# A change to a kernel

A Trainium2 kernel in raw Bass. Each change is traced through the code before it is run; then its result is given, and at the end why.

## The inputs

From the reference program:

~~~python
D_MODEL = 1024
BATCH = 1
SEQ = 128
DEPTH = 1
DEC_BATCH = 1
DEC_SEQ = 512
PAST_LEN = 128
GRID_W = 64
HEAD_DIM = 64
N_Q_HEADS = 8
N_KV_HEADS = 2
GROUP = N_Q_HEADS // N_KV_HEADS
ATTN_WIDTH = N_Q_HEADS * HEAD_DIM
KV_WIDTH = N_KV_HEADS * HEAD_DIM
RG_WIDTH = D_MODEL - ATTN_WIDTH
RG_BLOCKS = 8
RG_BLOCK = RG_WIDTH // RG_BLOCKS
CONV_W = 4
C_LRU = 8.0
N_EXPERTS = 16
CAP_FACTOR = 2
D_EXPERT = 1024
Q_BLOCK = 128
ROPE_THETA = 10000.0
NORM_EPS = 1e-6
ALPHA = (2.0 * DEPTH) ** 0.25
BETA = (8.0 * DEPTH) ** -0.25
IN_WIDTH = ATTN_WIDTH + 2 * KV_WIDTH + 2 * RG_WIDTH
kernel_name = "hybrid_gqa_rglru_ec_moe_diffusion_step"
_drawn_inputs = setup_inputs
def setup_inputs(seed: int = 0) -> dict:
    key = jax.random.key(seed)
    ks = jax.random.split(key, 32)
    nrm = lambda k, s, sc: jax.random.normal(k, s, jnp.float32) * sc
    D = D_MODEL
    u = jax.random.uniform(ks[15], (DEPTH, 2, RG_WIDTH), jnp.float32, 0.9, 0.999)
    s = u ** (1.0 / C_LRU)
    rg_lambda = jnp.log(s) - jnp.log1p(-s)
    return {
        'x_prompt': nrm(ks[0], (BATCH, SEQ, D), 1.0),
        'x_sample': nrm(ks[1], (DEC_BATCH, DEC_SEQ, D), 1.0),
        'cache_k': nrm(ks[2], (DEC_BATCH, DEPTH, PAST_LEN, N_KV_HEADS, HEAD_DIM), 1.0),
        'cache_v': nrm(ks[3], (DEC_BATCH, DEPTH, PAST_LEN, N_KV_HEADS, HEAD_DIM), 1.0),
        'state_h': nrm(ks[4], (DEC_BATCH, DEPTH, 2, RG_WIDTH), 0.5),
        'c': nrm(ks[5], (DEC_BATCH, D), 1.0),
        'c_ctx': nrm(ks[6], (D,), 1.0),
        'w_mod': nrm(ks[7], (DEPTH, D, 6 * D), D ** -0.5),
        'b_mod': nrm(ks[8], (DEPTH, 6 * D), 0.02),
        'w_in': nrm(ks[9], (DEPTH, D, IN_WIDTH), D ** -0.5),
        'q_norm_g': 1.0 + nrm(ks[10], (DEPTH, HEAD_DIM), 0.02),
        'k_norm_g': 1.0 + nrm(ks[11], (DEPTH, HEAD_DIM), 0.02),
        'conv_w': nrm(ks[12], (DEPTH, CONV_W, RG_WIDTH), CONV_W ** -0.5),
        'conv_b': nrm(ks[13], (DEPTH, RG_WIDTH), 0.02),
        'w_rg_a': nrm(ks[14], (DEPTH, 2, RG_BLOCKS, RG_BLOCK, RG_BLOCK), RG_BLOCK ** -0.5),
        'b_rg_a': nrm(ks[16], (DEPTH, 2, RG_WIDTH), 0.02),
        'w_rg_x': nrm(ks[17], (DEPTH, 2, RG_BLOCKS, RG_BLOCK, RG_BLOCK), RG_BLOCK ** -0.5),
        'b_rg_x': nrm(ks[18], (DEPTH, 2, RG_WIDTH), 0.02),
        'rg_lambda': rg_lambda,
        'w_out': nrm(ks[19], (DEPTH, D, D), BETA * D ** -0.5),
        'ln1_g': 1.0 + nrm(ks[20], (DEPTH, D), 0.02),
        'ln1_b': nrm(ks[21], (DEPTH, D), 0.02),
        'w_router': nrm(ks[22], (DEPTH, D, N_EXPERTS), D ** -0.5),
        'w_gate_up': nrm(ks[23], (DEPTH, N_EXPERTS, D, 2 * D_EXPERT), D ** -0.5),
        'w_down': nrm(ks[24], (DEPTH, N_EXPERTS, D_EXPERT, D), BETA * D_EXPERT ** -0.5),
        'ln2_g': 1.0 + nrm(ks[25], (DEPTH, D), 0.02),
        'ln2_b': nrm(ks[26], (DEPTH, D), 0.02),
    }
def setup_inputs(seed=0):
    import zlib
    import numpy as np
    out = dict(_drawn_inputs(seed))
    spreads = {}
    factors = {'cache_k': 7.295,
     'cache_v': 7.531,
     'q_norm_g': 8.0,
     'k_norm_g': 7.863,
     'b_rg_a': 21.993,
     'b_rg_x': 6.879,
     'ln2_b': 2.803}
    for name, (base, spread) in spreads.items():
        noise = np.random.default_rng([zlib.crc32(name.encode()), seed]).standard_normal(out[name].shape)
        drawn = base * np.exp(spread * noise) if base else spread * noise
        out[name] = __import__('jax').numpy.asarray(drawn.astype(out[name].dtype))
    for name, factor in factors.items():
        out[name] = (out[name] * factor).astype(out[name].dtype)
    return out
~~~

## The kernel

This version passes the check below. Parts that the changes do not touch are left out, as marked.

~~~python
from contextlib import ExitStack
import numpy as np
import concourse.bass as bass
from concourse import mybir
F32 = mybir.dt.float32
F32R = mybir.dt.float32r
U32 = mybir.dt.uint32
ALU = mybir.AluOpType
ACT = mybir.ActivationFunctionType
AX = mybir.AxisListType
P = 128
D = 1024
KC = D // P
N_S, N_P = 512, 128
NT = N_S + N_P
HN = NT // 2
CH = NT // P
PC = CH - 1
# ... lines 19 to 23 left out
RJ = RG // P
NE, CAP_S, CAP_P = 16, 64, 16
SL = CAP_S + CAP_P
# ... lines 27 to 34 left out
H2 = D // 2
D4 = D // 4
# ... lines 37 to 39 left out
def expert_order():
    order = []
    for e in range(NE + 1):
        if e < NE:
            order += [("gu", e, k) for k in range(KC)]
        if e:
            order += [("dn", e - 1, m) for m in range(KC // 2)]
    return order
ORDER = expert_order()
GU0 = {e: ORDER.index(("gu", e, 0)) for e in range(NE)}
# ... lines 50 to 56 stand in the diff
R_BANK = (6, 4, 6, 4, 6, 4, 6, 4)
FIRST = 3
N_F = FIRST * P
H_SEQ = (0, 1, 2, 3, 4, 5, 6, 8, 9, 7) + tuple(range(10, 16))
WARM = (12, 5, 8, 3, 12)
WARM_TOP = (13, 76, 12)
LAST_CUTS = ((0, 512, 0), (512, 768, 512), (768, 1024, 1536))
SCAN_AT = {3: (0, 1), 5: (2,), 6: (3,)}
RG_SUM_AT = {7: 0, 8: 1, 9: 2, 10: 3}
RG_HI_AT = {8: 0, 9: 1, 10: 2, 11: 3}
RG_LO_AT = {10: (0,), 11: (1,), 12: (2,), 13: (3,)}
W_HI_AT = {10: 0, 11: 1, 12: 2, 13: 3, 14: 4, 15: 5}
W_LO_AT = {14: 0, 15: 1}
K_OUT = (0, 1, 2, 4, 5, 6, 7, 3)
MOD4_AT = (2, 2, 2, 2, 3, 3, 3, 3)
FIN_BANK, FIN_ACT, FIN_ADD = (4, 2, 6, 0, 4), 3, 2
OUT_ORDER = (PC,) + tuple(range(PC))
N_HOLD = 8
# ... lines 75 to 83 stand in the diff
    return 2 * u + 2 * ((u + PC - 1) // PC)
def quarters(row):
    return row.rearrange("a (h n) -> (a h) n", h=4)
def build(nc, t):
    with ExitStack() as ctx:
        _build(nc, ctx, t)
def _build(nc, ctx, t):
    def sem(name):
        return ctx.enter_context(nc.semaphore(name))
# ... lines 93 to 98 left out
    Fz = Ez + 40960
    assert Fz + 40960 <= nc.sbuf_usable_end
    small = [base]
    def at(name, shape, off, dt=F32):
        return nc.alloc_sbuf_tensor_at(name, shape, dt, offset=off)
# ... lines 104 to 112 left out
    ident = consts[:, 0:P]
# ... lines 114 to 139 left out
    idx_u = tile("idx_u", [SL, NE], U32)
# ... lines 141 to 148 left out
    tsel = tile("tsel", [CAP_S, 4, NE])
    ring = at("ring", [P, RING, 1024], Bz)
    xt = at("xt", [P, CH, D], Cz)
# ... lines 152 to 163 left out
    b_row, m_row = at("b_row", [P, D4], Dz + 3 * B10), at("m_row", [P, D4], Fz + 39936)
# ... lines 165 to 167 left out
    qT = at("qT", [P, 4, NT], Fz)
    kT = at("kT", [P, NKV, NT + PAST], Fz + 10240)
    V = at("V", [P, 6, KVW], Fz + 16384)
    Z = Fz + 19456
    rows, grow, ones = at("rows", [P, P], Fz + 2048), at("grow", [1, P], Fz + 2560), at("ones", [1, P], Fz + 3072)
    m_rowA = [at(f"m_rowA{n}", [P, P], Fz + 512 * n) for n in range(4)]
    xnT = at("xnT", [P, KC, NT], Fz + 5120)
# ... lines 175 to 187 left out
    h2 = [at("h2_0", [P, D], Fz), at("h2_1", [P, D], Fz + 4096)]
    h2T = at("h2T", [P, KC, P], Fz + 8192)
    G1 = [at("G1s", [P, D], Fz + 12288), at("G1p", [P, D], Fz + 16384)]
    ln1g = at("ln1g", [P, D], Fz + 20480)
    ln1b = at("ln1b", [P, D], Fz + 24576)
    sc2 = [at("sc2s", [P, D], Fz + 16384), at("sc2p", [P, D], Fz + 28672)]
    sh2 = [at("sh2s", [P, D], Fz + 32768), at("sh2p", [P, D], Fz + 36864)]
    b5_row = at("b5_row", [P, D4], Fz + 36864)
# ... lines 196 to 202 stand in the diff
    y_odd, y_sum = at("y_odd", [SL, D], Fz + 20480), at("y_sum", [SL, D], Fz + 24576)
    XF_SLOT = (GU0[NE - 1] + 3) % NSLOT
    assert XF_SLOT + 3 <= N_LOW
    xf = at("xf", [P, CH, D], Dz + 8192 * XF_SLOT)
    iota = at("iota", [SL, NT], Fz)
    hot = [at("hot0", [SL, P], Fz + 8192, F32R), at("hot1", [SL, NT], Fz + 4096, F32R)]
    yh = [at("yh0", [SL, D], Bz + 24576, F32R), at("yh1", [SL, D], Dz + 8192 * XF_SLOT + 20480, F32R)]
    yl = [at("yl0", [SL, D], Bz + 28672, F32R), at("yl1", [SL, D], Fz + 28672, F32R)]
    ln2g = at("ln2g", [P, D], Fz + 32768)
    ln2b = at("ln2b", [P, D], Fz + 36864)
    G2 = at("G2", [SL, D], Cz)
    ysc = [at("ysc0", [SL, D], Cz + 4096), at("ysc1", [SL, D], Cz + 8192)]
    gate_s, gate_p = at("gate_s", [P, H2], Cz + 12288), at("gate_p", [64, H2], Cz + 14336)
    h_s, h_p = at("h_s", [P, H2], Cz + 16384), at("h_p", [64, H2], Cz + 18432)
    PS = ctx.enter_context(nc.psum_tensor("PS", [P, 4096], F32))
    def bank(b, lo=0, hi=512, rows=P):
        return PS[0:rows, 512 * b + lo:512 * b + hi]
    rt_w = t["w_router"][0].rearrange("(k p) e -> p k e", p=P)
# ... lines 221 to 228 stand in the diff
    y_s = t["y_sample"][0].rearrange("(c p) d -> p c d", p=P)
    x_s = t["x_sample"][0].rearrange("(c p) d -> p c d", p=P)
    rows_in, more_in, cols_ok, misc_in = sem("rows_in"), sem("more_in"), sem("cols_ok"), sem("misc_in")
    x_in = [sem(f"x_in{c}") for c in range(CH)]
    w_qkv_in = [sem(f"w_qkv_in{m}") for m in range(4)]
    landed = [sem(f"landed{s}") for s in range(RING // 2)]
    cache_in = sem("cache_in")
    rows_t, zeroed, ct_ok = sem("rows_t"), sem("zeroed"), sem("ct_ok")
# ... lines 237 to 247 left out
    brow_in, mod_row = sem("brow_in"), sem("mod_row")
# ... lines 249 to 255 left out
    out_ps, out_free, g1_in, var2_ok, std2_ok, y2_ok, acc_ok = (
        sem("out_ps"), sem("out_free"), [sem("g1s_in"), sem("g1p_in")], sem("var2_ok"), sem("std2_ok"), sem("y2_ok"),
        sem("acc_ok"))
    mod2_in, sc2_in, h_ok, h_out = sem("mod2_in"), sem("sc2_in"), sem("h_ok"), [sem("h_out0"), sem("h_out1")]
    x2_t, h2_ok, lg_ps, lmax_ok, lexp_ok, aff_ok, aff_t = (sem("x2_t"), sem("h2_ok"), sem("lg_ps"), sem("lmax_ok"),
                                                           sem("lexp_ok"), sem("aff_ok"), sem("aff_t"))
    top_ok, top_t, slot_ok = sem("top_ok"), sem("top_t"), sem("slot_ok")
    gathered, x_t = [sem("gathered0"), sem("gathered1")], sem("x_t")
# ... lines 264 to 271 stand in the diff
    ln2_in, var3_ok, std3_ok, y_out, pool_out = (
        sem("ln2_in"), sem("var3_ok"), sem("std3_ok"), sem("y_out"), sem("pool_out"))
    stored = sem("stored")
    dve_seq, pool_seq = sem("dve_seq"), sem("pool_seq")
    def landed_wait(eng, unit):
        eng.wait_ge(landed[unit % 4], 16 * (unit // 4 + 1))
    U_R, U_MB, U_O, U_G = 8, 12, 24, 28
    def row_home(n):
# ... lines 280 to 290 left out
    def _(sp):
        sp.dma_start(rows[R_C:R_CTX, :], t["c"][0].rearrange("(r p) -> r p", p=P)).then_inc(rows_in, 16)
        sp.dma_start(consts[:], t["consts"][:, 0:P + 256]).then_inc(rows_in, 16)
        def stream(u, dst, src):
            v = u - 4
            if v >= U_O:
                sp.wait_ge(split_lo, 32)
            elif v >= U_MB:
                sp.wait_ge(mod_used, 16 + 2 * (v - U_MB + 1))
            elif v >= U_R:
                sp.wait_ge(split_lo, 16 + 2 * (v - U_R + 1))
            elif v >= 0:
                sp.wait_ge(mod_used, 2 * (v + 1))
            sp.dma_start(dst, src).then_inc(landed[u % 4], 16)
        def slots(u, w=1024):
            return ring[:, 2 * (u % 4):2 * (u % 4) + 2, 0:w]
        def x_load(c):
            src = x_s[:, c, :] if c < PC else t["x_prompt"][0]
            sp.dma_start(xt[:, c, :], src).then_inc(x_in[c], 16)
        for c in range(FIRST):
            x_load(c)
        for hf in range(2):
# ... lines 313 to 315 left out
            for m in range(2 * hf, 2 * hf + 2):
                sp.dma_start(w_qkv[:, 2 * m:2 * m + 2, 0:QKV], w_in_v[:, 2 * m:2 * m + 2, 0:QKV]).then_inc(w_qkv_in[m], 16)
# ... lines 318 to 320 left out
        sp.dma_start(w_rt[:], rt_w).then_inc(misc_in, 16)
# ... lines 322 to 327 left out
        sp.wait_ge(y2_ok, 1)
        for m in range(4):
            stream(U_G + m, slots(U_G + m), w_mod_v[:, 2 * m:2 * m + 2, 5, :])
        sp.wait_ge(out_ps, 2 * CH + 1)
        for n, (kind, e, k) in enumerate(ORDER):
            s = n % NSLOT
            if n == N_HOLD:
                sp.wait_ge(gathered[0], 16)
            if n == N_LOW:
                sp.wait_ge(mod_used, 6 * KC)
            if n >= NSLOT:
                sp.wait_ge(W_used, n - NSLOT + 1)
# ... lines 340 to 348 stand in the diff
        for c in range(CH):
            if c == 1:
                sp.wait_ge(scattered, 16 * (NE - 1))
            sp.dma_start(xf[:, c, :], acc_dram[c * P:(c + 1) * P, :]).then_inc(acc_in[c], 16)
        for c in range(FIN_ADD, CH):
            sp.wait_ge(y_out, c + 1 - FIN_ADD)
            sp.dma_start(y_s[:, c, :] if c < PC else t["y_prompt"][0], xf[:, c, :]).then_inc(acc_in[c], 16)
        for c in range(FIN_ADD, CH):
            sp.wait_ge(acc_in[c], 32)
    @block.gpsimd
    def _(pool):
        seq = [0]
        def link(ins):
            seq[0] += 1
            ins.then_inc(pool_seq, 1)
            pool.wait_ge(pool_seq, seq[0])
# ... lines 365 to 371 left out
        pool.memset(cT[:], 0.0).then_inc(zeroed, 1)
        link(pool.memset(mhalf[:], -0.5))
        pool.memset(ones[:], 1.0).then_inc(zeroed, 1)
# ... lines 375 to 397 left out
        def bias_row(m):
            for row in range(2):
                pool.dma_start(b_row[row:P:MG, :], quarters(t["b_mod"][:, (m + 2) * D:(m + 3) * D])).then_inc(brow_in, 16)
        def store_row(m):
            pool.wait_ge(mod_row, m + 1)
# ... lines 403 to 405 left out
        pool.wait_ge(mod_row, 1)
        bias_row(1)
        store_row(0)
        pool.wait_ge(mod_row, 2)
# ... lines 410 to 419 left out
        for dst, src, done in ((G1[1], mods_dram[0, 1], g1_in[1]), (ln1g, t["ln1_g"][0], ln1_in), (ln1b, t["ln1_b"][0], ln1_in),
# ... lines 421 to 424 left out
            pool.dma_start(dst[:], src.partition_broadcast(P)).then_inc(done, 16)
        def h_store(i):
            pool.wait_ge(h_ok, 2 * i + 2)
            c = OUT_ORDER[i]
            pool.dma_start(h2_dram[c * P:(c + 1) * P, :], h2[i % 2][:]).then_inc(h_out[i % 2], 16)
# ... lines 430 to 432 left out
            pool.dma_start(acc_dram[c * P:(c + 1) * P, :], xt[:, c, :]).then_inc(acc_out, 16)
        pool.wait_ge(out_free, 2)
        pool.dma_start(sc2[0][:], mods_dram[2, 0].partition_broadcast(P)).then_inc(sc2_in, 16)
        for i in range(CH):
            h_store(i)
            acc_store(i)
            if i == 0:
                link(pool.memset(b5_row[:], 0.0))
# ... lines 441 to 447 stand in the diff
            if e:
                pool.wait_ge(scattered, 16 * e)
            if e == NE - 2:
                pool.wait_ge(acc_in[0], 16)
# ... lines 452 to 463 stand in the diff
            pool.dma_start(quarters(mods_dram[3, s:s + 1, :]), m5_row[s:P:MG, :]).then_inc(row_out, 16)
        pool.wait_ge(row_out, 128)
        pool.wait_ge(acc_out, 16 * CH)
        pool.dma_start(G2[0:CAP_S, :], mods_dram[3, 0].partition_broadcast(CAP_S)).then_inc(g2_in, 16)
        pool.dma_start(G2[CAP_S:SL, :], mods_dram[3, 1].partition_broadcast(CAP_P)).then_inc(g2_in, 16)
        pool.dma_start(ln2g[:], t["ln2_g"][0].partition_broadcast(P)).then_inc(ln2_in, 16)
# ... lines 470 to 476 stand in the diff
            if e == 2:
                pool.wait_ge(ln2_in, 32)
                for c in range(FIN_ADD):
                    pool.dma_start(y_s[:, c, :], ln2b[:]).then_inc(stored, 16)
        pool.wait_ge(stored, 16 * (2 + FIN_ADD))
        for c in range(FIN_ADD):
            pool.wait_ge(scaled_ok, c + 1)
            pool.dma_start(y_s[:, c, :], xf[:, c, :], accum_op=ALU.add).then_inc(stored, 16)
        pool.wait_ge(stored, 16 * (2 + 2 * FIN_ADD))
        pool.wait_ge(pool_out, 32)
    def x_bank(h):
        return bank(XT_B[h], 0, 4 * SL)
# ... lines 489 to 496 left out
        last = copy(PT[u % 2][h][:], PS[:, 2048:2048 + NT])
# ... lines 498 to 501 left out
    def _(act):
# ... lines 503 to 506 left out
        for r0, src in ((R_CW, t["conv_w"][0].rearrange("w (j p) -> (w j) p", p=P)),
# ... lines 508 to 512 left out
            act.dma_start(rows[r0:r0 + src.shape[0], :], src).then_inc(more_in, 16)
        act.wait_ge(zeroed, 2)
# ... lines 515 to 518 left out
        def split_w(k, src, w):
            act.activation(WAh[:, k, 0:w], src[:, k, 0:w], ACT.Copy).then_inc(split_hi, 1)
        def mod_row_copy(n):
            act.wait_ge(mod_used, 4 * (n + 1))
            act.activation(m_rowA[n][:], row_home(n)[0], ACT.Copy).then_inc(mrow_ok, 1)
        def xT_copy(c):
            act.wait_ge(h_t, c + 1)
            b = 4 + 2 * (c % 2)
            act.activation(xnT[:, :, c * P:(c + 1) * P], PS[:, 512 * b:512 * b + 1024].rearrange("p (k n) -> p k n", k=KC),
                           ACT.Copy).then_inc(xT_ok, 1)
        def xT_half(n):
            act.wait_ge(h_t, FIRST + n + 1)
            c, k = FIRST + n // 2, 4 * (n % 2)
            act.activation(xnT[:, k:k + 4, c * P:(c + 1) * P], bank(5).rearrange("p (k n) -> p k n", k=4),
                           ACT.Copy).then_inc(xT_ok, 1)
# ... lines 534 to 579 left out
        def qk_evac(c):
            act.wait_ge(qk_t, c + 1)
            o = c * P if c < PC else N_S
            act.activation(qT[:, :, o:o + P], bank(2).rearrange("p (j n) -> p j n", j=4), ACT.Copy,
                           scale=-SCALE)
            o = c * P if c < PC else N_S + PAST
            act.activation(kT[:, :, o:o + P], bank(3, 0, 256).rearrange("p (j n) -> p j n", j=2), ACT.Copy).then_inc(qk_ok, 1)
        def split_rg(g, k):
            landed_wait(act, U_R + k // 2)
            act.activation(WX[g][0][:, k, :], ring[:, k, RG * g:RG * g + RG], ACT.Copy).then_inc(split_hi, 1)
        for c in range(CH):
# ... lines 591 to 602 left out
            act.activation(V[:, c if c < PC else 5, :], bank(b + 1, KVW, 2 * KVW), ACT.Copy).then_inc(v_ok, 1)
# ... lines 604 to 609 left out
        def xr_evac(j):
            act.wait_ge(r_ps, j + 1)
            b = R_BANK[j]
            act.activation(xr[:, j, 2:2 + HN], bank(b, 0, HN), ACT.Copy)
            act.activation(xr[:, j, 2 + HN:2 + N_S], bank(b + 1, 0, N_S - HN), ACT.Copy)
            act.activation(xr[:, j, 518:518 + N_P], bank(b + 1, N_S - HN, HN), ACT.Copy).then_inc(r_ok, 1)
# ... lines 616 to 625 left out
        act.activation(kT[:, :, N_S:N_S + PAST], bank(3, 0, 256).rearrange("p (j n) -> p j n", j=2),
                       ACT.Copy).then_inc(qk_ok, 1)
# ... lines 628 to 673 left out
        def pt_copy(out, in_):
            return act.activation(out, in_, ACT.Copy)
        def rs_evac(p):
# ... lines 677 to 679 left out
            act.activation(Rs[p % 2][:, 0:N_S], bank(7), ACT.Copy).then_inc(rs_in, 1)
        def cat_evac(p):
            act.wait_ge(o_ok, p + 1)
            act.activation(Hh[:, p, :], Rs[p % 2][:], ACT.Copy).then_inc(cat_hi, 1)
        def out_hi(n):
# ... lines 685 to 687 left out
            if k == KC - 1:
                act.wait_ge(mod_row, 3)
            landed_wait(act, U_O + k // 2)
            split_w(k, ring, 1024)
        for u in range(1, UNITS):
# ... lines 693 to 702 left out
            if u in RG_HI_AT:
                j = RG_HI_AT[u]
                act.wait_ge(rg_sum, j + 1)
                act.activation(Hh[:, 4 + j, :], hst[1][:, j, :], ACT.Copy).then_inc(rg_hi, 1)
# ... lines 707 to 715 left out
        def h2_evac(i):
            for h in range(2):
# ... lines 718 to 720 left out
                act.activation(h2T[:, 4 * h:4 * h + 4, :], bank(4 + h).rearrange("p (k n) -> p k n", k=4),
                               ACT.Copy).then_inc(h2_ok, 1)
# ... lines 723 to 726 left out
        for i in range(CH):
# ... lines 728 to 734 left out
            std(i, 1)
            if i == CH - 1:
                act.activation(table_scr[:, 0:1], epsc[:], ACT.Exp)
            act.wait_ge(y2_ok, i + 1)
            act.activation(xt[:, c, :], xt[:, c, :], ACT.Copy, scale=ALPHA).then_inc(acc_ok, 1)
            if i == 2:
                act.wait_ge(lmax_ok, 1)
                act.activation(aff[:, PC, :], aff[:, PC, :], ACT.Exp).then_inc(lexp_ok, 1)
# ... lines 743 to 751 stand in the diff
                act.wait_ge(acc_out, 16 * CH)
            else:
                act.wait_ge(gu_ok, 2 * e - 1)
            act.activation(gate_s[:], bank(GATE_B), ACT.Silu).then_inc(act_ok, 1)
# ... lines 756 to 765 stand in the diff
                act.wait_ge(y_ok, e)
            b = dn_banks(e)[1]
            for a in range(2):
# ... lines 769 to 784 stand in the diff
        steps = [0]
        def step(ins):
            steps[0] += 1
            ins.then_inc(act_seq, 1)
            act.wait_ge(act_seq, steps[0])
        act.wait_ge(y_ok, NE - 1)
        act.wait_ge(W_used, len(ORDER) - 4)
        act.activation(yh[0][0:CAP_S, :], ysc[0][0:CAP_S, :], ACT.Copy).then_inc(yh_ok, 1)
        for h in range(2):
            act.wait_ge(y_ok, NE + h)
            act.activation(yh[1][0:CAP_S, H2 * h:H2 * h + H2], ysc[1][0:CAP_S, H2 * h:H2 * h + H2], ACT.Copy).then_inc(yh_ok, 1)
        odd_half(NE - 1)
        act.wait_ge(y_ok, NE + 2)
        act.activation(yh[1][CAP_S:SL, :], ysc[1][CAP_S:SL, :], ACT.Copy).then_inc(yh_ok, 1)
# ... lines 799 to 801 left out
        def scaled(c):
            act.wait_ge(z_ok, c + 1)
            act.activation(xf[:, c, :], xf[:, c, :], ACT.Copy, scale=rstd[:, c:c + 1]).then_inc(scaled_ok, 1)
# ... lines 805 to 810 left out
        step(act.activation(xt[:, 3, :], PS[:, 512 * FIN_BANK[FIN_ACT]:512 * FIN_BANK[FIN_ACT] + D], ACT.Copy, accum_out=fin[:, 0, 0:1]))
        step(act.activation(nmr[:, FIN_ACT:FIN_ACT + 1], fin[:, 0, 0:1], ACT.Copy, scale=-1.0 / D))
        step(act.activation(xt[:, 4, :], xt[:, 3, :], ACT.Square, bias=nmr[:, FIN_ACT:FIN_ACT + 1], accum_out=fin[:, 1, 0:1]))
        act.activation(fin[:, 0, 0:1], fin[:, 1, 0:1], ACT.Sqrt, bias=epsc[:, 0:1], scale=1.0 / D).then_inc(std3_ok, 1)
        std3(4, 4)
    @block.tensor
    def _(pe):
# ... lines 818 to 822 left out
        pe.wait_ge(zeroed, 2)
        pe.transpose(bank(3, 0, R_CW), rows[0:R_CW, :], ident[0:R_CW, 0:R_CW]).then_inc(rows_t, 1)
        pe.matmul(bank(3, 256, 256 + P), ones[:], grow[:], start=True, stop=True).then_inc(rows_t, 1)
        def warm(n):
            for _ in range(WARM[n]):
                pe.transpose(bank(7, 0, P), ident, ident)
# ... lines 829 to 849 left out
        def row_transpose(n):
            pe.wait_ge(mrow_ok, n + 1)
            pe.transpose(row_home(n)[1], m_rowA[n][:], ident).then_inc(mrow_t, 1)
        def x_transposes_of(c):
# ... lines 854 to 857 left out
            for k in range(KC):
                last = pe.transpose(PS[:, lo + k * P:lo + (k + 1) * P], xt[:, c, k * P:(k + 1) * P], ident)
            last.then_inc(h_t, 1)
        def x_transposes_half(n):
# ... lines 862 to 867 left out
            for m in range(4):
                k = k0 + m
                last = pe.transpose(bank(5, m * P, (m + 1) * P), xt[:, c, k * P:(k + 1) * P], ident)
# ... lines 871 to 873 left out
        pe.transpose(bank(3, P, P + R_END), rows[0:R_END, :], ident[0:R_END, 0:R_END]).then_inc(rows_t, 1)
# ... lines 875 to 890 left out
        def qk_transposes(c):
# ... lines 892 to 897 left out
            for j in range(4):
                pe.transpose(bank(2, j * P, (j + 1) * P), qr[c % 2][:, j * P:(j + 1) * P], ident)
            for j in range(2):
                last = pe.transpose(bank(3, j * P, (j + 1) * P), kd[c % 2][:, j * P:(j + 1) * P], ident)
# ... lines 902 to 939 left out
        def rg_columns(j):
            g, b, cs = j // RJ, R_BANK[j], slice((j % RJ) * P, (j % RJ + 1) * P)
# ... lines 942 to 944 left out
            elif j == 5:
                pe.wait_ge(mod_row, 1)
            else:
                pe.wait_ge(r_ok, j - 1)
            for k in range(KC):
                if j % RJ == 0:
                    pe.wait_ge(split_lo, 8 + 8 * g + k + 1)
                w = (WX[g][0][:, k, cs], WX[g][1][:, k, cs])
# ... lines 953 to 978 left out
        for m in range(2):
            last = pe.transpose(bank(3, m * P, (m + 1) * P), ckd[:, m * P:(m + 1) * P], ident)
# ... lines 981 to 989 left out
        def scores(u):
# ... lines 991 to 994 left out
            rows = [slice(64 * h, 64 * h + 64) for h in range(2)]
# ... lines 996 to 1005 left out
        def prob_transposes(u, h):
# ... lines 1007 to 1010 left out
            for k in range(5):
                last = pe.transpose(PS[:, 2048 + k * P:2048 + (k + 1) * P], prob[u % 2][h][:, k * P:(k + 1) * P], ident)
            if h and c == 0:
                pe.wait_ge(pr_ok, 2 * p + 2)
                for h_ in range(2):
                    last = pe.transpose(bank(5, N_P * (h_ + 1), N_P * (h_ + 2)), pp[:, h_, :], ident)
            last.then_inc(pt_ps, 1)
        def values(u):
# ... lines 1019 to 1021 left out
            vs = slice(g * HD, (g + 1) * HD)
            if c == 0:
                if p:
                    pe.wait_ge(o_ok, p)
                else:
                    pe.wait_ge(mod_row, 2)
# ... lines 1028 to 1036 left out
        def sum_rows(p):
            pe.wait_ge(rb_ok, 2 * (p + 1))
            pe.wait_ge(op_ok, p + 1)
            pe.wait_ge(mod_row, 3)
            for c in range(PC):
                for h in range(2):
                    last = pe.matmul(PS[64 * h:64 * h + 64, 3584 + c * P:3584 + (c + 1) * P], RB[h][:, c, :], ident,
# ... lines 1044 to 1066 left out
        def x2_transposes(i, h):
# ... lines 1068 to 1070 left out
            for m in range(4):
                k = 4 * h + m
                last = pe.transpose(bank(4 + h, m * P, (m + 1) * P), h2[i % 2][:, k * P:(k + 1) * P], ident)
# ... lines 1074 to 1081 left out
        def warm_top(n):
            for _ in range(WARM_TOP[n]):
                pe.transpose(bank(3, 256, 256 + P), ident, ident)
# ... lines 1085 to 1093 left out
        def out_half(i, h):
# ... lines 1095 to 1097 left out
            for n, k in enumerate(K_OUT):
                x = (Hh[:, k, c * P:(c + 1) * P], Hl[:, k, c * P:(c + 1) * P])
                cs = slice(512 * h, 512 * h + 512)
                last = three(bank(b), x, (WAh[:, k, cs], WAl[:, k, cs]), n == 0, n == KC - 1)
# ... lines 1102 to 1105 left out
        for n, k in enumerate(K_OUT):
# ... lines 1107 to 1110 left out
            for h in range(2):
                cs = slice(512 * h, 512 * h + 512)
                last = three(bank(h), x, (WAh[:, k, cs], WAl[:, k, cs]), n == 0, n == KC - 1)
# ... lines 1114 to 1130 left out
        pe.transpose(PS[0:NE, 3584 + P:3584 + 2 * P], aff[:, PC, :], ident).then_inc(aff_t, 1)
# ... lines 1132 to 1135 left out
        logits(CH - 1)
        pe.wait_ge(aff_ok, 2)
        pe.wait_ge(top_ok, 1)
        for c in range(2):
            last = pe.transpose(bank(7, c * P, (c + 1) * P, rows=TR), aff[:, c:c + 3, :], ident)
        last.then_inc(aff_t, 1)
        warm_top(1)
        pe.wait_ge(top_ok, 2)
# ... lines 1144 to 1191 stand in the diff
                    for j in range(4):
                        pe.matmul(PS[32 * j:32 * j + 32, 512 * b:512 * b + 512], x[:, 32 * (j % 2):32 * (j % 2) + 32],
                                  w[:, lo + 512 * (j // 2):lo + 512 * (j // 2) + 512], start=(k == 0), stop=(k == KC - 1))
                for j in range(4):
                    last = pe.matmul(PS[32 * j:32 * j + 32, 512 * GU_P_B:512 * GU_P_B + 512], x[:, CAP_S:SLQ],
                                     w[:, 512 * j:512 * j + 512], start=(k == 0), stop=(k == KC - 1))
            else:
# ... lines 1199 to 1205 stand in the diff
                    lo = 1024 * (f % 2)
                    for j in range(4):
# ... lines 1208 to 1223 stand in the diff
            pe.wait_ge(acc_in[c], 16)
            if c == PC:
                pe.wait_ge(z_ok, 1)
            if FIN_BANK[c] == dn_banks(NE - 1)[0]:
                pe.wait_ge(y_ok, NE + 2)
            out = [bank(FIN_BANK[c] + h) for h in range(2)]
            for h in range(2):
                pe.matmul(out[h], ident, xf[:, c, 512 * h:512 * h + 512], start=True, stop=False)
            rs = slice(0, CAP_S) if c < PC else slice(CAP_S, SL)
# ... lines 1233 to 1246 left out
    def _(dve):
        seq = [0]
        def link(ins):
            seq[0] += 1
            ins.then_inc(dve_seq, 1)
            dve.wait_ge(dve_seq, seq[0])
        def layer_stats(src, c):
            for h in range(2):
                last = dve.bn_stats(stats[:, c, h, :], src[:, 512 * h:512 * h + 512])
# ... lines 1256 to 1291 left out
        def mod_cols(n, plus):
            dve.wait_ge(mrow_t, n + 1)
            w, hf = n % 2, n // 2
            src = row_home(n)[1].rearrange("p (q m) -> p q m", q=4)
            lo = R_BM + 8 * w + 4 * hf
            for s_ in range(2):
                last = dve.scalar_tensor_tensor(modT[:, w, s_, 4 * hf:4 * hf + 4], src[:, :, s_], plus, cols[:, lo:lo + 4],
                                                ALU.add, ALU.add)
            last.then_inc(modT_ok, 1)
        def split_lo_w(n, src, w):
            dve.wait_ge(split_hi, n + 1)
            dve.tensor_tensor(WAl[:, n % 8, 0:w], src[:, n % 8, 0:w], WAh[:, n % 8, 0:w].bitcast(F32),
# ... lines 1304 to 1313 left out
        def h_parts(piece):
            k = piece % KC
            cs = slice(0, N_F) if piece < KC else slice(N_F, NT)
            dve.wait_ge(hmod_ok, h_at(piece))
            link(dve.tensor_copy(Hh[:, k, cs], xnT[:, k, cs]))
            dve.tensor_tensor(Hl[:, k, cs], xnT[:, k, cs], Hh[:, k, cs].bitcast(F32), ALU.subtract).then_inc(h_lo, 1)
# ... lines 1320 to 1358 left out
        def qk_finish(c):
# ... lines 1360 to 1363 left out
            src = qc
            if c < PC:
# ... lines 1366 to 1369 left out
                src = y
            dve.wait_ge(rs_ok, c + 1)
            link(dve.reciprocal(rsq[:, c % 2, :], rsq[:, c % 2, :]))
            link(dve.tensor_tensor(heads(y[:], 10), heads(src[:], 10), rsq[:, c % 2, :].unsqueeze(2).broadcast_to([P, 10, HD]),
# ... lines 1374 to 1408 left out
        def mod_row_sum(m):
# ... lines 1410 to 1415 left out
            dve.scalar_tensor_tensor(out[:], PS[:, b:b + D4], 1.0 if m == 2 else 0.0, bias[:],
                                     ALU.add, ALU.add).then_inc(mod_row, 1)
# ... lines 1418 to 1537 left out
        def residual(i):
# ... lines 1539 to 1541 left out
            for h, (lo, hi, at) in enumerate(cuts):
                cs = slice(lo, hi)
# ... lines 1544 to 1550 left out
                dve.tensor_tensor(h2[i % 2][:, cs], PS[:, at:at + hi - lo], G1[0 if c < PC else 1][:, cs],
                                  ALU.mult).then_inc(out_free, 1)
                dve.wait_ge(out_free, 2 * i + h + 1)
                link(dve.scalar_tensor_tensor(x[:, cs], x[:, cs], ALPHA, h2[i % 2][:, cs], ALU.mult, ALU.add))
                if i < CH - 1:
                    last = dve.bn_stats(stats[:, c, h, :], x[:, cs])
# ... lines 1557 to 1574 left out
        def modulated(i):
# ... lines 1576 to 1584 left out
            for h in range(2):
                cs = slice(512 * h, 512 * h + 512)
                dve.scalar_tensor_tensor(y[:, cs], y[:, cs], rstd[:, c:c + 1], sh2[s_][:, cs], ALU.mult,
# ... lines 1588 to 1617 left out
        dve.wait_ge(zeroed, 1)
        link(top(bank(7, P, 2 * P, rows=NE), NE, CAP_S, CAP_P))
        dve.tensor_scalar(topf[0:NE, CAP_S:SL], topi[0:NE, CAP_S:SL], float(N_S), None, ALU.add).then_inc(top_ok, 1)
# ... lines 1621 to 1625 left out
        link(top(bank(7, 0, TW, rows=TR), TR, 0, CAP_S))
        dve.tensor_copy(topr[TB:TR, 0:CAP_S][:, ::-1], topv[TB:TR, 0:CAP_S])
        dve.tensor_copy(topf[0:NE, 0:CAP_S], topi[0:NE, 0:CAP_S])
        dve.tensor_scalar(topf[TB:TR, 0:CAP_S][:, ::-1], topi[TB:TR, 0:CAP_S], float(TW), None, ALU.add).then_inc(top_ok, 1)
        dve.wait_ge(top_t, 1)
        va, ia = (slots_of(n, rows=CAP_S)[:, 0:NE] for n in (0, 2))
        vb, ib = tsel[:, 2, :], tsel[:, 3, :]
        vp, ip = (slots_of(n)[CAP_S:SL, 0:NE] for n in (0, 2))
        first, diff = tsel[:, 0, :], tsel[:, 1, :]
        link(dve.tensor_copy(tsel[:, 2:4, :], bank(7, TW + TR, TW + 3 * TR, rows=CAP_S).rearrange("p (w n) -> p w n", w=2)[:, :, TB:TR]))
        dve.tensor_tensor(first, va, vb, ALU.is_ge)
        link(dve.tensor_tensor(diff, ia, ib, ALU.subtract))
        link(dve.tensor_tensor(diff, diff, first, ALU.mult))
        dve.tensor_copy(idx_u[CAP_S:SL, :], ip)
        dve.tensor_tensor(idx_u[0:CAP_S, :], diff, ib, ALU.add).then_inc(slot_ok, 1)
        dve.tensor_tensor(g_slot[0:CAP_S, :], va, vb, ALU.max)
# ... lines 1642 to 1664 stand in the diff
            return dve.scalar_tensor_tensor(ysc[e % 2][0:CAP_S, H2 * a:H2 * a + H2], PS[64 * a:64 * a + 64, 512 * b:512 * b + 512],
                                            g_slot[0:CAP_S, e:e + 1], G2[0:CAP_S, H2 * a:H2 * a + H2], ALU.mult, ALU.mult)
        def y_prompt_rows(e):
            b = dn_banks(e)[1]
            for a in range(2):
                dve.wait_ge(odd_ok, 2 * e + a + 1)
                last = dve.scalar_tensor_tensor(y_sum[CAP_S:SL, H2 * a:H2 * a + H2], PS[32 * a:32 * a + CAP_P, 512 * b:512 * b + 512],
                                                g_slot[CAP_S:SL, e:e + 1], y_odd[CAP_S:SL, H2 * a:H2 * a + H2], ALU.mult, ALU.add)
            link(last)
            return dve.tensor_tensor(ysc[e % 2][CAP_S:SL, :], y_sum[CAP_S:SL, :], G2[CAP_S:SL, :], ALU.mult)
        def y_evac(e):
            dve.wait_ge(W_used, DN_END[e] + 1)
            if e == 0:
                dve.wait_ge(g2_in, 32)
            if e >= 2:
                dve.wait_ge(scattered, 16 * (e - 1))
            if e < NE - 1:
                y_sample_half(e, 0)
                y_sample_half(e, 1)
                y_prompt_rows(e).then_inc(y_ok, 1)
            else:
                for h in range(2):
# ... lines 1687 to 1709 stand in the diff
        y_lo(0, 0, 0, D)
        y_evac(NE - 1)
        dve.wait_ge(ln2_in, 32)
        def fin_stats(c, n):
            for h in range(2):
                dve.wait_ge(fin_ps, 2 * c + h + 1)
                last = dve.bn_stats(stats[:, c, h, :], bank(FIN_BANK[c] + h))
            link(last)
            dve.bn_aggr(mv[:, c, :], stats[:, c]).then_inc(var3_ok, 1)
            dve.wait_ge(var3_ok, n)
        def centred(c):
            src = PS[:, 512 * FIN_BANK[c]:512 * FIN_BANK[c] + D]
            if c == FIN_ACT:
                dve.wait_ge(act_seq, 2)
                dve.scalar_tensor_tensor(xf[:, c, :], src, nmr[:, c:c + 1], ln2g[:], ALU.add, ALU.mult)
            else:
                dve.scalar_tensor_tensor(xf[:, c, :], src, mv[:, c, 0:1], ln2g[:], ALU.subtract, ALU.mult)
# ... lines 1727 to 1733 left out
        y_lo(1, 1, H2, D)
        y_prompt_rows(NE - 1).then_inc(y_ok, 1)
        dve.wait_ge(yh_ok, 4)
        dve.tensor_tensor(yl[1][CAP_S:SL, :], ysc[1][CAP_S:SL, :], yh[1][CAP_S:SL, :].bitcast(F32), ALU.subtract).then_inc(yl_ok, 1)
# ... lines 1738 to 1749 left out
_INS = ["x_prompt", "x_sample", "cache_k", "cache_v", "state_h", "c", "c_ctx", "w_mod", "b_mod", "w_in", "q_norm_g",
        "k_norm_g", "conv_w", "conv_b", "w_rg_a", "b_rg_a", "w_rg_x", "b_rg_x", "rg_lambda", "w_out", "ln1_g", "ln1_b",
        "w_router", "w_gate_up", "w_down", "ln2_g", "ln2_b"]
_OUTS = [("y_prompt", (1, N_P, D)), ("y_sample", (1, N_S, D)), ("new_k", (1, 1, N_P, NKV, HD)),
         ("new_v", (1, 1, N_P, NKV, HD)), ("new_h", (1, 1, 2, RG))]
def shape_constants():
# ... lines 1756 to 1760 left out
    ang = np.concatenate([(tok // GRID_W)[:, None] * inv, (tok % GRID_W)[:, None] * inv], axis=1)
    cs = np.stack([np.cos(ang), np.sin(ang)], axis=1).reshape(4, P, 2, 2 * nf)
    out[:, P:P + 256] = cs.transpose(1, 0, 2, 3).reshape(P, 256)
    out[:, P + 256:] = np.arange(NT)
    return out
def kernel(**inputs):
# ... lines 1767 to 1770 left out
    for name in _INS + ["consts"]:
        a = shape_constants() if name == "consts" else np.ascontiguousarray(inputs[name])
        arrays[f"in_{name}"] = a
        t[name] = nc.dram_tensor(f"in_{name}", a.shape, mybir.dt.from_np(a.dtype), kind="ExternalInput").ap()
    for name, shape in _OUTS:
        t[name] = nc.dram_tensor(f"out_{name}", shape, F32, kind="ExternalOutput").ap()
# ... lines 1777 to 1779 left out
~~~

## The check

Each version is built for the chip and then run in the instruction-level simulator with its race detector on. The run must end, and the outputs must be finite and agree with the reference within bounds. A version can fail by a data race, a semaphore race, a deadlock, NaN or inf, wrong values, a read of memory that it has not written, or a refusal by the build. The simulator fills memory that was never written with NaN and refuses most reads of bytes that still belong to an earlier tile. The race detector takes semaphore waits and drains, with what follows from them, as order. Queue order serves between TensorE's matmuls and transposes, except in the row-tile case below; on another engine it does not order a compute instruction's write after an earlier compute instruction's read, whatever the distance. It also counts as data races, when nothing orders them, two engines on one PSUM bank and 32-partition quadrant, reads included; two matmuls from different row tiles of one tiling mode into one bank and quadrant; and two Pool instructions in which different Q7 cores both read or both write the same 16 partitions, the cores being counted from each operand's start partition. A wait on an engine's compute instruction covers its earlier compute instructions. Most reads of SBUF or PSUM bytes last written under another tensor's name are refused, padding included.

## Change 1, to the kernel above

~~~diff
--- before.py
+++ after.py
@@ -50,7 +50,7 @@
 DN0 = {e: ORDER.index(("dn", e, 0)) for e in range(NE)}
 GU_END = {e: GU0[e] + KC - 1 for e in range(NE)}
 DN_END = {e: DN0[e] + KC // 2 - 1 for e in range(NE)}
-X_AT, H_AT = 3, 2
+X_AT = 3
 N_PAIR = NQ // 2
 UNITS = N_PAIR * PC
 Q_BANK = (0, 2, 6, 4, 0)
@@ -75,9 +75,8 @@
 R_C, R_CTX, R_BM, R_CW, R_CB, R_BA, R_BX, R_LAM, R_H0, R_END = 0, 8, 16, 64, 80, 84, 92, 100, 108, 116
 def gate_bank(n):
     return ((2, 0) if n < 8 else (6, 4))[n % 2]
-GATE_B, UP_B, GU_P_B, HT_B, XT_B = 0, 1, 3, 2, (6, 7)
+GATE_B, UP_B, GU_P_B, XT_B = 0, 1, 3, (6, 7)
 SLQ = 96
-PR = 48
 def dn_banks(e):
     return (4, 5) if e < NE - 1 else (0, 1)
 def exps_of(u):
@@ -196,7 +195,7 @@
     m5_row = at("m5_row", [P, D4], Fz + 32768)
     wr = [at(f"wr{s}", [P, 2048], Dz + 8192 * s if s < N_LOW else Bz + 8192 * (s - N_LOW)) for s in range(NSLOT)]
     assert 8192 * N_LOW <= 65536 + 40960
-    Xg = [at("Xg0", [SL, D], Fz), at("Xg1", [SL, D], Fz + 4096)]
+    Xg = [at("Xg0", [SLQ, D], Fz), at("Xg1", [SLQ, D], Fz + 4096)]
     XB = 4 * KC * SLQ
     XT = [at(f"XT{b}", [P, KC, SLQ], Fz + 8192 + b * XB) for b in range(2)]
     HT = [at(f"HT{b}", [P, KC, SLQ], Fz + 8192 + (2 + b) * XB) for b in range(2)]
@@ -221,8 +220,8 @@
     w_mod_v = t["w_mod"][0].rearrange("(k p) (g n) -> p k g n", p=P, n=D)
     w_in_v = t["w_in"][0].rearrange("(k p) n -> p k n", p=P)
     w_out_v = t["w_out"][0].rearrange("(k p) n -> p k n", p=P)
-    w_gu_v = t["w_gate_up"][0].rearrange("e (k p) n -> e p k n", p=P)
-    w_dn_v = t["w_down"][0].rearrange("e (k p) n -> e p k n", p=P)
+    w_gu_v = t["w_gate_up"][0].rearrange("e (p k) n -> e p k n", p=P)
+    w_dn_v = t["w_down"][0].rearrange("e (p m k) n -> e p m (k n)", p=P, k=2)
     mods_dram = nc.dram_tensor("mods_scratch", (4, 2, D), F32, kind="Internal").ap()
     h2_dram = nc.dram_tensor("h2_scratch", (NT, D), F32, kind="Internal").ap()
     acc_dram = nc.dram_tensor("acc_scratch", (NT, D), F32, kind="Internal").ap()
@@ -264,8 +263,8 @@
     w_in_slot = [sem(f"w_in_slot{s}") for s in range(NSLOT)]
     g2_in, W_used = sem("g2_in"), sem("W_used")
     xT_s = [sem("xT_s0"), sem("xT_s1")]
-    act_ok, gu_ok, ht_ps, hTs_ok, hTp_ok, odd_ok = (
-        sem("act_ok"), sem("gu_ok"), sem("ht_ps"), sem("hTs_ok"), sem("hTp_ok"), sem("odd_ok"))
+    act_ok, gu_ok, hTs_ok, hTp_ok, odd_ok = (
+        sem("act_ok"), sem("gu_ok"), sem("hTs_ok"), sem("hTp_ok"), sem("odd_ok"))
     y_ok, acc_out, scattered, acc_in = sem("y_ok"), sem("acc_out"), sem("scattered"), [sem(f"acc_in{c}") for c in range(CH)]
     hot_ok, yh_ok, yl_ok, fin_ps, act_seq, z_ok, scaled_ok = (
         sem("hot_ok"), sem("yh_ok"), sem("yl_ok"), sem("fin_ps"), sem("act_seq"), sem("z_ok"), sem("scaled_ok"))
@@ -340,9 +339,8 @@
             if kind == "gu":
                 sp.dma_start(wr[s][:], w_gu_v[e][:, k, :]).then_inc(w_in_slot[s], 16)
             else:
-                sp.dma_start(wr[s][:].rearrange("p (k n) -> p k n", k=2),
-                             w_dn_v[e][:, 2 * k:2 * k + 2, :]).then_inc(w_in_slot[s], 16)
-        sp.wait_ge(x_t, 2 * (NE - 1))
+                sp.dma_start(wr[s][:], w_dn_v[e][:, k, :]).then_inc(w_in_slot[s], 16)
+        sp.wait_ge(xT_s[1], NE - 1)
         sp.dma_start(iota[:], t["consts"][0:SL, P + 256:]).then_inc(misc_in, 16)
         sp.wait_ge(W_used, GU0[NE - 1] + 6)
         sp.wait_ge(scattered, 16 * (NE - 2))
@@ -441,7 +439,7 @@
                 for row in range(2):
                     pool.dma_start(b5_row[row:P:MG, :], quarters(t["b_mod"][:, 5 * D:6 * D])).then_inc(brow_in, 16)
         def gather(e):
-            pool.indirect_dma_start(Xg[e % 2][:], None, h2_dram, bass.IndirectOffsetOnAxis(ap=idx_u[:, e:e + 1], axis=0)
+            pool.indirect_dma_start(Xg[e % 2][0:SL, :], None, h2_dram, bass.IndirectOffsetOnAxis(ap=idx_u[:, e:e + 1], axis=0)
                                     ).then_inc(gathered[e % 2], 16)
         def scatter(e):
             pool.wait_ge(y_ok, e + 1)
@@ -452,12 +450,13 @@
             pool.indirect_dma_start(acc_dram, bass.IndirectOffsetOnAxis(ap=idx_u[:, e:e + 1], axis=0), ysc[e % 2][:], None,
                                     compute_op=ALU.add).then_inc(scattered, 16)
         pool.wait_ge(lg_ps, CH)
-        for buf in (XT[0], XT[1], HT[0], HT[1]):
-            pool.memset(buf[:, :, SL:SLQ], 0.0).then_inc(zeroed, 1)
+        pool.memset(XT[0][:, :, SL:SLQ], 0.0).then_inc(zeroed, 1)
         pool.wait_ge(slot_ok, 1)
         pool.wait_ge(h_out[0], 48)
         pool.wait_ge(h_out[1], 32)
         gather(0)
+        pool.wait_ge(zeroed, 3)
+        link(pool.memset(Xg[1][64:SLQ, :], 0.0))
         gather(1)
         pool.wait_ge(mod_row, 4)
         for s in range(2):
@@ -470,7 +469,11 @@
         pool.dma_start(ln2b[:], t["ln2_b"][0].partition_broadcast(P)).then_inc(ln2_in, 16)
         for e in range(NE):
             if e + 2 < NE:
-                pool.wait_ge(x_t, 2 * e + 2)
+                if e:
+                    pool.wait_ge(xT_s[1], e + 1)
+                else:
+                    pool.wait_ge(x_t, 2)
+                    link(pool.memset(Xg[0][64:SLQ, :], 0.0))
                 gather(e + 2)
             if e:
                 scatter(e - 1)
@@ -743,9 +746,6 @@
         h2_evac(CH - 1)
         act.wait_ge(lmax_ok, 2)
         act.activation(aff[:, 0:PC, :], aff[:, 0:PC, :], ACT.Exp).then_inc(lexp_ok, 1)
-        def x_copy(e):
-            act.wait_ge(x_t, 2 * e + 1)
-            act.activation(XT[e % 2][:, 0:4, 0:SL], x_bank(0).rearrange("p (k s) -> p k s", k=4), ACT.Copy).then_inc(xT_s[0], 1)
         def silu_gate(e):
             act.wait_ge(W_used, GU_END[e] + 1)
             if e == 0:
@@ -756,10 +756,6 @@
             if e:
                 act.wait_ge(gu_ok, 2 * e)
             act.activation(gate_p[:], bank(GU_P_B, rows=64), ACT.Silu).then_inc(act_ok, 1)
-        def hT_copy(e):
-            act.wait_ge(ht_ps, 2 * e + 1)
-            act.activation(HT[e % 2][:, :, 0:CAP_S].rearrange("p (a b) s -> p b a s", a=2),
-                           bank(HT_B).rearrange("p (b a s) -> p b a s", b=4, a=2), ACT.Copy).then_inc(hTs_ok, 1)
         def odd_half(e):
             act.wait_ge(W_used, DN_END[e] + 1)
             if e:
@@ -769,16 +765,12 @@
                 act.activation(y_odd[CAP_S:SL, H2 * a:H2 * a + H2], PS[64 + 32 * a:64 + 32 * a + CAP_P, 512 * b:512 * b + 512],
                                ACT.Copy, scale=g_slot[CAP_S:SL, e:e + 1]).then_inc(odd_ok, 1)
         act.activation(table_scr[:, 0:1], epsc[:], ACT.Silu)
-        act.wait_ge(zeroed, 6)
-        x_copy(0)
+        act.wait_ge(x_t, 1)
+        act.activation(XT[0][:, 0:4, 0:SL], x_bank(0).rearrange("p (k s) -> p k s", k=4), ACT.Copy).then_inc(xT_s[0], 1)
         for n in range(len(ORDER)):
             for e in range(NE):
                 if n == GU_END[e]:
                     silu_gate(e)
-                if e + 1 < NE and n == GU0[e] + X_AT:
-                    x_copy(e + 1)
-                if n == GU_END[e] + H_AT:
-                    hT_copy(e)
                 if n == DN_END[e] and e < NE - 1:
                     odd_half(e)
         act.activation(table_scr[:, 0:1], epsc[:], ACT.Sqrt)
@@ -1144,48 +1136,27 @@
         for n, src in enumerate((topv, topr, topf)):
             last = pe.transpose(slots_of(n), src[:], ident[0:TR, 0:TR])
         last.then_inc(top_t, 1)
-        def x_transposes(e):
-            pe.wait_ge(gathered[e % 2], 16 * (e // 2 + 1))
-            for h in range(2):
-                if e:
-                    pe.wait_ge(xT_s[h], e)
-                else:
-                    pe.wait_ge(slot_ok, 2)
-                if h and e >= 2:
-                    pe.wait_ge(hTp_ok, e - 1)
-                for m in range(4):
-                    last = pe.transpose(x_bank(h)[:, m * SL:(m + 1) * SL], Xg[e % 2][:, (4 * h + m) * P:(4 * h + m + 1) * P],
-                                        ident[0:SL, 0:SL])
-                last.then_inc(x_t, 1)
-        def h_transposes(e):
-            pe.wait_ge(gu_ok, 2 * e + 1)
-            if e:
-                pe.wait_ge(hTs_ok, e)
-            else:
-                pe.wait_ge(mod_row, 4)
-            for m in range(4):
-                last = pe.transpose(bank(HT_B, m * P, (m + 1) * P), h_s[:, m * P:(m + 1) * P], ident)
-            last.then_inc(ht_ps, 1)
-            pe.wait_ge(gu_ok, 2 * e + 2)
-            pe.wait_ge(xT_s[1], min(e + 2, NE))
-            if e:
-                pe.wait_ge(hTp_ok, e)
-            for m in range(4):
-                last = pe.transpose(bank(XT_B[1], 4 * SL + m * PR, 4 * SL + (m + 1) * PR), h_p[0:PR, m * P:(m + 1) * P],
-                                    ident[0:PR, 0:PR])
-            last.then_inc(ht_ps, 1)
+        def first_transposes():
+            xk = Xg[0][0:SL, :].rearrange("s (p k) -> s k p", k=KC)
+            pe.wait_ge(gathered[0], 16)
+            pe.wait_ge(slot_ok, 2)
+            for k in range(KC):
+                last = pe.transpose(x_bank(k // 4)[:, k % 4 * SL:(k % 4 + 1) * SL], xk[:, k, :], ident[0:SL, 0:SL])
+                if k % 4 == 3:
+                    last.then_inc(x_t, 1)
         mod_group(5, U_G, range(5, KC))
         warm_top(2)
-        x_transposes(0)
-        pe.wait_ge(zeroed, 6)
+        first_transposes()
+        pe.wait_ge(zeroed, 3)
         for n, (kind, e, k) in enumerate(ORDER):
             s = n % NSLOT
             w = wr[s]
             pe.wait_ge(w_in_slot[s], 16 * (n // NSLOT + 1))
             if kind == "gu":
-                if k % 4 == 0:
-                    pe.wait_ge(xT_s[k // 4], e + 1)
-                if k == 0 and e:
+                if e == 0 and k % 4 == 0:
+                    pe.wait_ge(xT_s[k // 4], 1)
+                if e and k == 0:
+                    pe.wait_ge(xT_s[1], e + 1)
                     pe.wait_ge(gu_ok, 2 * e)
                 x = XT[e % 2][:, k, :]
                 for b, lo in ((GATE_B, 0), (UP_B, 1024)):
@@ -1199,7 +1170,6 @@
                 bs, bp = dn_banks(e)
                 if k == 0:
                     pe.wait_ge(hTs_ok, e + 1)
-                    pe.wait_ge(hTp_ok, e + 1)
                     if e and e < NE - 1:
                         pe.wait_ge(y_ok, e)
                 for f in (2 * k, 2 * k + 1):
@@ -1208,16 +1178,13 @@
                         pe.matmul(PS[32 * j:32 * j + 32, 512 * bs:512 * bs + 512],
                                   HT[e % 2][:, f, 32 * (j % 2):32 * (j % 2) + 32],
                                   w[:, lo + 512 * (j // 2):lo + 512 * (j // 2) + 512], start=(f == 0), stop=(f == KC - 1))
+                if k == 0:
+                    pe.wait_ge(hTp_ok, e + 1)
                 for j in range(4):
                     f, lo = 2 * k + j // 2, 1024 * (j // 2) + 512 * (j % 2)
                     last = pe.matmul(PS[32 * j:32 * j + 32, 512 * bp:512 * bp + 512], HT[e % 2][:, f, CAP_S:SLQ],
                                      w[:, lo:lo + 512], start=(k == 0), stop=(k == KC // 2 - 1))
             last.then_inc(W_used, 1)
-            if kind == "gu" and e + 1 < NE and k == X_AT:
-                x_transposes(e + 1)
-            for e_ in range(NE):
-                if n == GU_END[e_] + H_AT:
-                    h_transposes(e_)
         pe.wait_ge(y_ok, NE - 1)
         pe.wait_ge(hot_ok, 2)
         for c in range(CH):
@@ -1642,23 +1609,36 @@
         dve.tensor_copy(g_slot[CAP_S:SL, :], vp)
         dve.tensor_tensor(idx_last[0:CAP_S, :], diff[:, NE - 2:NE], ib[:, NE - 2:NE], ALU.add)
         dve.tensor_copy(idx_last[CAP_S:SL, :], ip[:, NE - 2:NE]).then_inc(slot_ok, 1)
-        def x_copy(e):
-            dve.wait_ge(x_t, 2 * e + 2)
-            dve.tensor_copy(XT[e % 2][:, 4:8, 0:SL], x_bank(1).rearrange("p (k s) -> p k s", k=4)).then_inc(xT_s[1], 1)
+        def x_turned(e):
+            dve.wait_ge(gathered[e % 2], 16 * (e // 2 + 1))
+            if e >= 2:
+                dve.wait_ge(W_used, GU_END[e - 2] + 1)
+            for q in range(3):
+                for r in range(4):
+                    last = dve.transpose(XT[e % 2][32 * r:32 * r + 32, :, 32 * q:32 * q + 32],
+                                         Xg[e % 2][32 * q:32 * q + 32, 256 * r:256 * r + 256].rearrange("s (i k) -> s k i", k=KC))
+            last.then_inc(xT_s[1], 1)
         def gate_times_up(e):
             dve.wait_ge(act_ok, 2 * e + 1)
-            if e:
-                dve.wait_ge(ht_ps, 2 * e - 1)
             dve.tensor_tensor(h_s[:], gate_s[:], bank(UP_B), ALU.mult).then_inc(gu_ok, 1)
             dve.wait_ge(act_ok, 2 * e + 2)
-            if e:
-                dve.wait_ge(ht_ps, 2 * e)
             dve.tensor_tensor(h_p[:], gate_p[:], PS[64:128, 512 * GU_P_B:512 * GU_P_B + 512], ALU.mult).then_inc(gu_ok, 1)
-        def hT_prompt(e):
-            dve.wait_ge(ht_ps, 2 * e + 2)
-            src = bank(XT_B[1], 4 * SL, 4 * SL + 4 * PR).rearrange("p (b s) -> p b s", b=4)
-            for a in range(2):
-                last = dve.tensor_copy(HT[e % 2][:, 4 * a:4 * a + 4, CAP_S:SL], src[:, :, 32 * a:32 * a + CAP_P])
+        def h_turned(e):
+            if e >= 2:
+                dve.wait_ge(W_used, DN_END[e - 2] + 1)
+            dve.wait_ge(gu_ok, 2 * e + 1)
+            for r in range(4):
+                cs = slice(256 * (r % 2), 256 * (r % 2) + 256)
+                for q in range(2):
+                    p0 = 64 * (r // 2) + 32 * q
+                    last = dve.transpose(HT[e % 2][32 * r:32 * r + 32, :, 32 * q:32 * q + 32],
+                                         h_s[p0:p0 + 32, cs].rearrange("s (i k) -> s k i", k=KC))
+            last.then_inc(hTs_ok, 1)
+            dve.wait_ge(gu_ok, 2 * e + 2)
+            for r in range(4):
+                cs, p0 = slice(256 * (r % 2), 256 * (r % 2) + 256), 32 * (r // 2)
+                last = dve.transpose(HT[e % 2][32 * r:32 * r + 32, :, CAP_S:SLQ],
+                                     h_p[p0:p0 + 32, cs].rearrange("s (i k) -> s k i", k=KC))
             last.then_inc(hTp_ok, 1)
         def y_sample_half(e, a):
             b = dn_banks(e)[0]
@@ -1687,23 +1667,22 @@
                     y_sample_half(e, h).then_inc(y_ok, 1)
         def one_hot():
             dve.wait_ge(misc_in, 32)
-            dve.wait_ge(x_t, 2 * NE)
             for i in range(2):
                 dve.tensor_scalar(hot[i][:], iota[:, 0:P if i == 0 else NT], idx_last[:, i:i + 1], None, ALU.is_equal).then_inc(hot_ok, 1)
         def y_lo(i, h, lo, hi):
             dve.wait_ge(yh_ok, i + h + 1)
             dve.tensor_tensor(yl[i][0:CAP_S, lo:hi], ysc[i][0:CAP_S, lo:hi], yh[i][0:CAP_S, lo:hi].bitcast(F32),
                               ALU.subtract).then_inc(yl_ok, 1)
-        x_copy(0)
+        dve.wait_ge(x_t, 2)
+        dve.tensor_copy(XT[0][:, 4:8, 0:SL], x_bank(1).rearrange("p (k s) -> p k s", k=4)).then_inc(xT_s[1], 1)
         mod_row_sum(3)
         for n in range(len(ORDER)):
             for e in range(NE):
                 if n == GU_END[e]:
                     gate_times_up(e)
+                    h_turned(e)
                 if e + 1 < NE and n == GU0[e] + X_AT:
-                    x_copy(e + 1)
-                if n == GU_END[e] + H_AT:
-                    hT_prompt(e)
+                    x_turned(e + 1)
                 if n == DN_END[e] and e < NE - 1:
                     y_evac(e)
         one_hot()
~~~

### Trace

1. Hunks in order.
- `H_AT`, `HT_B`, `PR`, `ht_ps` removed.
- `Xg` grows from `SL` = 80 to `SLQ` = 96 partitions at the same offsets `Fz`, `Fz + 4096`.
- `w_gu_v` becomes `(p k)`, `w_dn_v` becomes `(p m k)` with k = 2.
- SP: the down load is `w_dn_v[e][:, k, :]`; the `iota` load waits `xT_s[1] >= 15`.
- Pool: gather into `[0:SL]`; one pad memset (`XT[0]`) instead of four; new memsets of `Xg[1][64:96]`, `Xg[0][64:96]`; gather waits changed.
- ACT: `x_copy`, `hT_copy` removed; one copy for expert 0; `zeroed >= 6` wait removed.
- PE: `first_transposes` only; `h_transposes` removed; `zeroed >= 3`; `hTp_ok` wait moved later.
- DVE: `x_turned`, `h_turned` (32x32 transposes); `ht_ps` waits and the `one_hot` wait on `x_t` removed.

2. Layout of X. `XT[32r+i, k, 32q+s] = Xg[32q+s, 256r + 8i + k]`. With p = 32r+i, feature = 8p+k, as `(p k)` gives for `w_gu_v`. `first_transposes` reads column 8p+k through `s (p k) -> s k p`. Both agree. Each DVE transpose has one SBUF input, 32 partitions, start at a multiple of 32, in blocks of 32x32, which the Trainium skill, page VectorE: DVE Perf Modes, gives as the form of this transpose. Whether the builder takes a three-dimensional operand here the Trainium skill does not say.

3. Layout of H. Gate matmul j writes partitions 32j with slots `32*(j%2)` and columns `512*(j//2)`, so `h_s` partition 64·half + slot. For r: features 256r.. lie in half r//2, columns `256*(r%2)`; `p0 = 64*(r//2)+32q` matches. `h_p` rows 0..31 hold half 0, rows 32..63 half 1: `p0 = 32*(r//2)` matches. Feature = 8p+f with f = 2m+k: `(p m k)` gives row 8p+2m+k, at columns `1024*k`, as `lo = 1024*(f%2)` reads. `(k n)` is contiguous, 2048 wide, equal to `wr[s]`. The values stay consistent.

4. Counts. `zeroed`: `cT`, `ones`, `XT[0]` pad = 3, all from Pool. `x_t` ends at 2. `xT_s[1]`: copy gives 1, `x_turned(e)` gives e+1, up to 16. PE waits e+1; Pool waits e+1 before `gather(e+2)` for e = 1..13, which frees `Xg[e%2]`. `hTs_ok`, `hTp_ok` reach e+1. All waits are reachable.

5. Deadlock? `ORDER`: gu0 0..7, gu1 8..15, dn0 16..19, gu2 20..27, dn1 28..31. DVE: `x_turned(1)` at n=3, `gate_times_up(0)`/`h_turned(0)` at 7, `x_turned(2)` at 11, which needs `gather(2)`. Pool reaches it after `mod_row >= 4` (`mod_row_sum(3)` precedes the DVE loop), `acc_out`, `x_t >= 2`. `gather(3)` needs `xT_s[1] >= 2` only and precedes `scatter(0)`. `gather(4)` follows `scatter(0)`, needing `y_evac(0)` at n=19; `x_turned(4)` is at n=35. No cycle.

6. Pad rows of `Xg`. `Xg[1][64:96]` is zeroed, linked, then `gather(1)` fills 0..79; rows 80..95 are written under the name before `x_turned(1)`, which waits `gathered[1] >= 16`. `Xg[0][64:96]` is zeroed after `x_t >= 2` (PE reads done, and PE waited for gather 0), then `gather(2)`. Does the `Xg[1]` memset collide with readers of `h2_1` at the same bytes? It follows `lg_ps >= 5`, `h_out[1] >= 32`, and `slot_ok`. Those close it.

7. Pool neighbours. The `XT[0]` memset spans 128 partitions; the `Xg[1]` memset starts at partition 64, so cores 0 and 1 by operand start write partitions that cores 4 and 5 wrote. `pool.wait_ge(zeroed, 3)` orders them, and `link` orders the `Xg[1]` memset before the `Xg[0]` one.

8. What did the removed `act.wait_ge(zeroed, 6)` order? `XB` = 3072. `XT0` at +8192..11264, `XT1` to 14336, `HT0` to 17408, `HT1` to 20480. These alias `h2T`, `G1s`, `sc2s`. ACT's copy into `XT[0][:, 0:4, 0:80]` waits `x_t >= 1`, which follows gather 0 and `slot_ok >= 2`, hence `lg_ps` and all earlier DVE work. It shares no bytes with the memset of columns 80..95 (bytes 320..384 of each 384-byte row). PE waits `zeroed >= 3` before reading them. `XT1` and both `HT` are now written across all 96 columns by DVE before PE reads. `h_p` rows 16..31 are products from zero pad slots, finite.

9. `h_s`, `h_p` reuse. `gate_times_up(e)` writes `h_s`; the previous reader is now `h_turned(e-1)` on the same engine. The `ht_ps` waits are gone, and queue order does not order a write after a read on DVE. Does a wait cover it? Before the write DVE waits only `act_ok >= 2e+1`.
- That ACT instruction waited `W_used >= GU_END[e]+1` and `gu_ok >= 2e-1`.
- e = 1: `W_used >= 16` is PE's gu1 k=7. PE's gu1 waits: `xT_s[1] >= 2` (`x_turned(1)`, n=3, before `h_turned(0)`) and `gu_ok >= 2` (before `h_turned(0)`). PE first waits `hTs_ok >= 1` at n=16, after that increment.
- So ACT and PE carry nothing from `h_turned(0)`.

10. DVE's own waits between n=7 and n=15. Inside `h_turned(0)`: `gu_ok >= 1`, `>= 2`, both earlier instructions. `x_turned(2)` at n=11 waits `gathered[0] >= 32` and `W_used >= 8`. `gather(2)` depends on `x_t >= 2`, `mod_row >= 4`, `acc_out`, all earlier than `h_turned(0)`. No `link` is printed in this stretch; `y_evac(0)` with its `link(last)` comes at n=19, later. The write of `h_s` in `gate_times_up(1)` is therefore unordered with the reads in `h_turned(0)`. The `h_p` write waits `act_ok >= 4`, whose source waited `gu_ok >= 2`, again earlier: the same gap.

11. Middle trips. e = 2: gu2 waits `xT_s[1] >= 3`, `x_turned(2)` at n=11, after `h_turned(0)` but before `h_turned(1)` at n=15. However `y_evac(0)` at n=19 runs `link(last)` in `y_prompt_rows`, a wait on a later DVE instruction that covers `h_turned(1)`. For e >= 2 the pair is ordered; only e = 1 lacks it.

12. Remaining places. `XT[e%2]` overwrite waits `W_used >= GU_END[e-2]+1`; `HT` waits `DN_END[e-2]+1`. `iota` over `Xg0` waits for `x_turned(14)`, its last reader. `hot0` (in `XT0`) follows `y_evac(14)`'s `W_used` wait; `hot1` over `Xg1` follows `x_turned(15)`, covered by later links, with gather 15 waited there.

13. Forecast. Layouts, counts and padding hold. The first fault met is the DVE write to `h_s` in `gate_times_up(1)` after the transposing reads of `h_turned(0)`, with no semaphore chain between them. The detector judges by waits, so this shows on every schedule. A build refusal of the transpose operands is possible but rests on nothing printed. A data race is expected.

Verdict before the run: it fails with a data race (chance of passing: 8 in 100).

### Result

The version failed with a data race.

~~~text
RaceCondition: Single-core race (core 0)
WRITE(h_s_197) without proper synchronization with prior op READ(h_s_197) which is DVE instruction #508, but this WRITE is only synchronized with DVE instructions through #507.
Prior Instruction I-7495 : DVE StreamTranspose wait:S[gu_ok]>=1 out=[dt.float32@HT0_178_set:[[768, 32], [96, 8], [1, 32]]] in=[dt.float32@h_s_197_set:[[512, 32], [1, 8], [8, 32]]] 
Current Instruction I-7523 : DVE TensorTensor wait:S[act_ok]>=3 out=[dt.float32@h_s_197_set:[[512, 128], [1, 512]]] in=[dt.float32@gate_s_195_set:[[512, 128], [1, 512]], dt.float32@PS_set+512:[[4096, 128], [1, 512]]] op=AluOpType.mult  update:S[gu_ok]++1
~~~

## Trying a fix

Steps 9 and 10 found this: #508 is a `StreamTranspose` of `h_turned(0)` reading `h_s`; I-7523, waiting `act_ok` at 3, is `gate_times_up(1)`, ordered only through #507. The `h_p` write shares the gap.

~~~diff
--- before.py
+++ after.py
@@ -1621,6 +1621,10 @@
         def gate_times_up(e):
             dve.wait_ge(act_ok, 2 * e + 1)
+            if e:
+                dve.wait_ge(hTs_ok, e)
             dve.tensor_tensor(h_s[:], gate_s[:], bank(UP_B), ALU.mult).then_inc(gu_ok, 1)
             dve.wait_ge(act_ok, 2 * e + 2)
+            if e:
+                dve.wait_ge(hTp_ok, e)
             dve.tensor_tensor(h_p[:], gate_p[:], PS[64:128, 512 * GU_P_B:512 * GU_P_B + 512], ALU.mult).then_inc(gu_ok, 1)
         def h_turned(e):
~~~

Before trip e, `hTs_ok` reaches e with the last `h_s` transpose of `h_turned(e - 1)`, and `hTp_ok` with its last `h_p` one; each wait covers the earlier reads. Both increments come from earlier DVE instructions, so no cycle forms and no count changes. The reuse of `Xg`, `XT`, `HT` and the banks traces clean. What remains is a later fault that the first one hid, in aliased bytes or left-out lines. Chance of passing: 86 in 100.

The patched version passed the check.

The run confirms that the two waits close the reported pair and that no other fault shows; the patched version was not run on a chip. The patch cures the fault in the check and keeps the whole change. The `hTp_ok` wait closes the same gap by the code, but no run tested it alone. Where `link(last)` already orders the pair, both waits add nothing.

## Why change 1 failed

The rule comes from the check: outside TensorE, queue order does not put a compute instruction's write after an earlier compute instruction's read, so a reader and a later writer on DVE need a semaphore wait or a drain, or an order that follows from one, between them. In the passing kernel TensorE read `h_s` and `h_p`, and the `ht_ps` waits guarded the writes.

Likely only the checker objects. The Trainium skill, page PSUM — Partial Sum Buffer, calls VectorE's queue strict FIFO, and 16 transposes (4 + 12) separate the last `h_s` read from the write.

The trace in hindsight. Steps 9 and 10 decided it, and they hold. Step 11's "only e = 1 lacks it" holds by the code through `link(last)` in `y_prompt_rows`; the failing run stopped at e = 1, so it did not test later trips. The doubt of steps 2 and 13 is settled: the build took the three-dimensional transpose operands. The patched version keeps the layouts, counts and pad memsets of steps 2 to 8, and its pass supports them in the simulator. Steps 6 and 8 leaned on the `lg_ps` increment, which is left out.

To carry over. When a change moves the reader of a reused buffer onto the engine that writes it and deletes the old cross-engine waits, check that a semaphore wait or a drain, direct or through a chain, still orders the next write after those reads. Test the first loop trips separately, since waits that cover later trips may not have occurred yet.
